# A change to a kernel

A Trainium2 kernel in raw Bass for eight cores. Each change is traced through the code before it is run; then its result is given, and at the end why.

## The inputs

From the reference program:

~~~python
D_MODEL = 1024
BATCH = 8
SEQ = 4096
DEPTH = 2
GRID_W = 64
CTX_LEN = 256
CHUNK = 128
A_HEADS = 4
A_HEAD_DIM = 128
A_W = A_HEADS * A_HEAD_DIM
B_GROUPS = 4
B_GROUP_DIM = 128
B_W = B_GROUPS * B_GROUP_DIM
AB_IN = 3 * A_W + 2 * B_W
AB_OUT = A_W + B_W
C_HEADS = 16
C_KV_HEADS = 4
C_GROUP = C_HEADS // C_KV_HEADS
C_HEAD_DIM = 64
C_Q_W = C_HEADS * C_HEAD_DIM
C_KV_W = C_KV_HEADS * C_HEAD_DIM
C_IN = 2 * C_Q_W + 2 * C_KV_W
WINDOW = 128
Q_BLOCK = 128
ROPE_BASE = 10000.0
NORM_EPS = 1e-6
NEG_INF = -1e30
N_EVEN = (DEPTH + 1) // 2
N_ODD = DEPTH // 2
def setup_inputs(seed: int = 0) -> dict:
    key = jax.random.key(seed)
    ks = jax.random.split(key, 16)
    def nrm(k, shape, s):
        return jax.random.normal(k, shape, jnp.float32) * s
    return {
        'x': nrm(ks[0], (BATCH, SEQ, D_MODEL), 1.0),
        'c': nrm(ks[1], (BATCH, D_MODEL), 1.0),
        'ctx': nrm(ks[2], (BATCH, CTX_LEN, D_MODEL), 1.0),
        'c_ctx': nrm(ks[3], (D_MODEL,), 1.0),
        'norm_g': 1.0 + nrm(ks[4], (DEPTH, D_MODEL), 0.02),
        'ada_w': nrm(ks[5], (DEPTH, D_MODEL, 3 * D_MODEL), 0.5 * D_MODEL ** -0.5),
        'ada_b': nrm(ks[6], (DEPTH, 3 * D_MODEL), 0.02),
        'w_in_ab': nrm(ks[7], (N_EVEN, D_MODEL, AB_IN), D_MODEL ** -0.5),
        'v_norm_g': 1.0 + nrm(ks[8], (N_EVEN, A_W), 0.02),
        'spatial_w': nrm(ks[9], (N_EVEN, A_HEADS, CHUNK, CHUNK), CHUNK ** -0.5),
        'spatial_b': 1.0 + nrm(ks[10], (N_EVEN, A_HEADS, CHUNK), 0.02),
        'w_out_ab': nrm(ks[11], (N_EVEN, AB_OUT, D_MODEL), AB_OUT ** -0.5),
        'w_in_c': nrm(ks[12], (N_ODD, D_MODEL, C_IN), D_MODEL ** -0.5),
        'sink_logit': nrm(ks[13], (N_ODD, C_HEADS), 0.5),
        'w_out_c': nrm(ks[14], (N_ODD, C_Q_W, D_MODEL), C_Q_W ** -0.5),
        'final_g': 1.0 + nrm(ks[15], (D_MODEL,), 0.02),
    }
~~~

## The kernel

This version passes the check below. Parts that the changes do not touch are left out, as marked.

~~~python
import numpy as np
import concourse.bass as bass
import concourse.mybir as mybir
from concourse.bass_utils import run_bass_kernel_spmd
F32 = mybir.dt.float32
BF16 = mybir.dt.bfloat16
AF = mybir.ActivationFunctionType
ALU = mybir.AluOpType
D = 1024
S = 4096
LC = 256
NT = S // 128
EPS = 1e-6
class Count:
# ... lines 15 to 26 left out
    def done(self, name, key):
        return self.step(name, key, 1)
    def landed(self, name, key, slot):
        return self.step(name + str(slot), key, 16)
    def at(self, name, key):
        where, value = self.known.get((name, key), (name, 1))
        return self.sem(where), value
# ... lines 34 to 39 left out
class Banks:
    def __init__(self, nc, known):
# ... lines 42 to 46 left out
        self.full = [nc.alloc_semaphore("full_%d" % i) for i in range(12)]
        self.free = [nc.alloc_semaphore("free_%d" % i) for i in range(12)]
        self.uses = [0] * 12
    def take(self, key, bank):
        n = self.uses[bank]
        self.uses[bank] = n + 1
        self.now[key] = (bank, n)
        return bank, n
    def of(self, key):
        return self.known.get(key, (0, 0))
    def filled(self, key):
        bank, n = self.of(key)
        return self.full[bank], n + 1
    def emptied(self, key):
        bank, n = self.of(key)
        return self.free[bank], n + 1
class Map:
    def __init__(self, nc, lo, size):
        self.nc, self.at, self.end = nc, lo, lo + size
    def t(self, name, shape, dt=F32):
        n = int(np.prod(shape[1:])) * (2 if dt == BF16 else 4)
        off = (self.at + 31) // 32 * 32
        assert off + n <= self.end, (name, off, n, self.end)
        self.at = off + n
        return self.nc.alloc_sbuf_tensor_at("s_" + name, list(shape), dt, offset=off)
    def sub(self, size):
        off = (self.at + 31) // 32 * 32
        assert off + size <= self.end, (off, size, self.end)
        self.at = off + size
        return Map(self.nc, off, size)
    def again(self):
        return Map(self.nc, self.at, self.end - self.at)
def ap(t, off, dims, p0=0, n=128):
    base = 0
    if type(t) is Bank:
        t, base = t.t, t.base
    row = int(np.prod(list(t.shape)[1:]))
    return bass.AP(t, p0 * row + base + off, [[row, n]] + [list(d) for d in dims])
PERM = np.array([p if p < 64 else 191 - p for p in range(128)])
def _tables():
    tb = {}
    tb["ident"] = np.eye(128, dtype=np.float32)
    r2 = np.arange(2)[:, None, None, None]
# ... lines 90 to 115 left out
    kk = np.arange(256)[None, :]
    be = 2 * np.pi * ((nn * kk) % 256) / 256.0
# ... lines 118 to 133 left out
def build(known):
    nc = bass.Bass("TRN2", target_bir_lowering=False)
    C = Count(nc, known[0])
    P = Banks(nc, known[1])
    def din(name, shape):
        return nc.dram_tensor(name, list(shape), F32, kind="ExternalInput")
# ... lines 140 to 150 left out
    d_xb = nc.dram_tensor("xb_scratch", [S, 512], BF16, kind="Internal")
    d_sgb = nc.dram_tensor("sgb_scratch", [128, 4, S], BF16, kind="Internal")
    d_yT = nc.dram_tensor("yT_scratch", [128, 8, S], BF16, kind="Internal")
    d_out = nc.dram_tensor("out", [S, D], F32, kind="ExternalOutput")
    lo = (nc.sbuf_base + 31) // 32 * 32
    M = Map(nc, lo, nc.sbuf_usable_end - lo)
    identF, identB, onesF = M.t("identF", [128, 128]), M.t("identB", [128, 128], BF16), M.t("onesF", [128, 128])
# ... lines 158 to 165 left out
    xd = [M.t("xd%d" % i, [128, D], BF16) for i in range(2)]
# ... lines 167 to 174 left out
    GT = [a.t("GT%d" % g, [128, 32, 128], BF16) for g in range(4)]
    syb = [a.t("syb0", [128, S], BF16)]
# ... lines 177 to 180 left out
    vhc = [a.t("vhc%d" % i, [128, 512], BF16) for i in range(2)]
# ... lines 182 to 194 left out
    winc = ek.again().t("winc", [128, 5, 8, 512], BF16)
# ... lines 196 to 198 left out
    st6 = [r.t("st6_%d" % i, [128, 12]) for i in range(2)]
    r0 = r.again()
    xt = [r.t("xt%d" % i, [128, D]) for i in range(4)]
    xn = [r.t("xn%d" % i, [128, D], BF16) for i in range(4)]
    stg = [r.t("stg%d" % i, [128, D]) for i in range(2)]
    r1 = r.again()
    hT = [r.t("hT%d" % i, [128, 8, 512], BF16) for i in range(2)]
    r2 = r.again()
# ... lines 207 to 210 left out
    ya = [r.t("ya%d" % i, [128, 512], BF16) for i in range(3)]
    sgo = [r.t("sgo%d" % i, [128, 512], BF16) for i in range(3)]
# ... lines 213 to 218 stand in the diff
    awst0 = [b.t("awst%d" % i, [128, 8, 256]) for i in range(4)]
    woutc = wo1
    b = r0.again()
    XR = [b.t("XR%d" % i, [128, 8, 512], BF16) for i in range(3)]
    XR.append(r1.again().t("XR3", [128, 8, 512], BF16))
    b = Map(nc, r1.at + 8192, p1_end - r1.at - 8192)
    TT = [b.t("TT%d" % i, [128, 32, 130], BF16) for i in range(2)]
    syb += [b.t("syb%d" % i, [128, S], BF16) for i in (1, 2)]
    b = r0.again()
# ... lines 228 to 237 stand in the diff
    ogT = [b.t("ogT%d" % i, [128, 8, 128], BF16) for i in range(2)]
    qr = [b.t("qr%d" % i, [128, D], BF16) for i in range(2)]
    on_t = [b.t("on0", [128, 256])]
    assert b.at <= r0.at
    b = wk.again()
    x1t = [b.t("x1t%d" % i, [128, D]) for i in range(6)]
    yTg = [b.t("yTg%d" % i, [128, 8, 256], BF16) for i in range(2)]
    t1 = [b.t("ra%d" % i, [128, 512]) for i in range(2)]
    t2 = [b.t("rb%d" % i, [128, 512]) for i in range(2)]
    b = Map(nc, r1.at, rk.end - r1.at)
# ... lines 248 to 280 stand in the diff
            extra += [("wt", k)] + ([("wlt", k + 2)] if k < 6 else [])
        extra += [("wcl", 0), ("wcl", 1)]
        for i in range(20):
            extra += [("wc", i)] + ([("wcl", i + 2)] if i < 18 else [])
        main = []
        for m in range(8):
            for j in range(4):
# ... lines 288 to 293 stand in the diff
            main.append(("mix", (m, 3)))
        first, rest = main[:24], main[24:]
        out = [("norm", t) for t in range(4)] + [("turn", (0, h)) for h in range(4)] + first
        done = 0
        for i, s_ in enumerate(rest):
            out.append(s_)
# ... lines 300 to 312 stand in the diff
    B_STEPS = (("QK", 0), ("QK", 1), ("PV", 0), ("QK", 2), ("PV", 1), ("QK", 3), ("PV", 2), ("PV", 3), ("ogT", 0),
               ("out", 0), ("fin", 0))
    def steps_3():
        at_a, at_b, out = {}, {}, []
        def a_next(t):
            i = at_a.get(t, 0)
            if 0 <= t < NT and i < len(A_STEPS):
                at_a[t] = i + 1
                out.append((A_STEPS[i], t))
# ... lines 322 to 337 left out
    S1, S2, SL = steps_1(), steps_2(), steps_3()
# ... lines 339 to 364 left out
    rope_n = {}
    for w, k in SL:
# ... lines 367 to 372 stand in the diff
        def take(key, banks=(0, 1, 2, 3, 4, 5), which=0):
            z, n = P.take(key, banks[ring[which] % len(banks)])
            ring[which] += 1
            return z, n
        def ada(l, cb):
            z, n = take(("ada", l, cb))
# ... lines 379 to 384 left out
            i.then_inc(P.full[z], 1)
        def modT_of(l, q, mod):
            z, n = take(("modT", l, q))
            e.wait_ge(*P.emptied(("ada", l, 7)))
# ... lines 389 to 392 left out
            i.then_inc(P.full[z], 1)
        def bcast(key, mod, p0, c0):
            z, n = take(key)
            e.wait_ge(*P.emptied(("ada", key[1], 11)))
            e.wait_ge(*C.at("ones", 0))
            e.wait_ge(P.free[z], n)
            e.matmul(out=P.f[z][:], lhsT=onesF[p0:p0 + 1, :], rhs=mod[p0:p0 + 1, c0:c0 + 512], start=True, stop=True
                     ).then_inc(P.full[z], 1)
# ... lines 401 to 415 left out
        def turn_pair(key, j_of, xs, ks, nt):
            z, n = take(key, (6, 7), 1)
            e.wait_ge(P.free[z], n)
            for i, k in enumerate(ks):
                for j, x_ in enumerate(xs):
                    o = i * nt + j * 128
                    last = e.transpose(out=P.b[z][:, o:o + 128], in_=x_[:, k * 128:(k + 1) * 128], identity=identB[:])
            last.then_inc(P.full[z], 1)
        e.wait_ge(*C.at("ident", 0))
        for cb in range(8):
# ... lines 426 to 435 left out
        for w, k in S1:
# ... lines 437 to 454 left out
            elif w in ("gb", "ga", "u"):
                m, c = k
                blk = {"gb": 4, "ga": 2, "u": 0}[w]
# ... lines 458 to 500 left out
            elif w == "cz":
# ... lines 502 to 508 left out
                i.then_inc(P.full[z], 1)
            elif w == "cf":
# ... lines 511 to 515 left out
                e.matmul(out=P.f[z][:, 0:256], lhsT=fc[:, 256:384], rhs=ZT[k][:, 256:512], start=False, stop=True
                         ).then_inc(P.full[z], 1)
            elif w == "co":
# ... lines 519 to 525 left out
                for kk in range(8):
                    i = e.matmul(out=P.f[z][:], lhsT=yTc[:, kk, j * 128:(j + 1) * 128], rhs=woutc[:, kk, cb * 512:(cb + 1) * 512],
                                 start=kk == 0, stop=kk == 7)
                i.then_inc(P.full[z], 1)
# ... lines 530 to 535 left out
        e.wait_ge(*C.at("tpad", 0))
        for w, (g, i) in S2:
# ... lines 538 to 543 stand in the diff
                        e.wait_ge(*P.emptied(("S1", g, jc)))
            else:
                e.wait_ge(*P.emptied(("M2", g, i)))
            e.wait_ge(P.free[z], n)
            if w == "S1":
                for jj in range(8):
                    for r2 in range(2):
                        r_ = slice(64 * r2, 64 * r2 + 64)
                        i_ = e.matmul(out=P.f[z][:, r2 * 512 + jj * 64:r2 * 512 + (jj + 1) * 64], lhsT=XR[i][r_, jj, g * 128:(g + 1) * 128],
                                      rhs=tab1[r_, i * 8 + jj, :], start=True, stop=True)
            elif w == "M2":
                for s in range(8):
                    i_ = e.matmul(out=P.f[z][:, s * 128:(s + 1) * 128], lhsT=GT[g][:, 8 * i + s, :], rhs=fc[:, 0:128], start=True, stop=True)
            else:
                for s in range(8):
# ... lines 559 to 563 left out
                    i_ = e.matmul(out=P.f[z][64:127, o:o + 128], lhsT=T_[:, sl, 2:65], rhs=tab2[:, t0 + 256:t0 + 384], start=False, stop=True)
            i_.then_inc(P.full[z], 1)
        for i in range(4):
# ... lines 567 to 597 stand in the diff
                    e.wait_ge(*C.at("yl", k))
                if k == 0:
                    e.wait_ge(*C.at("wsx", 7))
                for cb in range(2):
                    z, n = P.take(("op", k, cb), Z[n_z % 2])
                    n_z += 1
                    e.wait_ge(P.free[z], n)
                    for kk in range(8):
                        i = e.matmul(out=P.f[z][:], lhsT=yTg[k // 2 % 2][:, kk, k % 2 * 128:(k % 2 + 1) * 128],
                                     rhs=wout[:, kk, cb * 512:(cb + 1) * 512], start=kk == 0, stop=kk == 7)
                    i.then_inc(P.full[z], 1)
            elif w == "turn":
                z, n = P.take(("lhT", k), X[n_x % 2])
                n_x += 1
                e.wait_ge(*C.at("xnl", k))
# ... lines 613 to 615 left out
                i.then_inc(P.full[z], 1)
            elif w in ("q0", "q1", "kv", "g0", "g1"):
                if w == "q0":
                    e.wait_ge(*P.emptied(("lhT", k)))
                blk = {"q0": 0, "q1": 1, "kv": 2, "g0": 3, "g1": 4}[w]
# ... lines 621 to 625 left out
                i.then_inc(P.full[z], 1)
            elif w == "qk":
# ... lines 628 to 631 left out
                for h in range(16):
                    r0 = 64 * (h // 8)
                    i = e.transpose(out=P.b[z][r0:r0 + 64, (h % 8) * 128:(h % 8 + 1) * 128], in_=qr[k % 2][:, h * 64:(h + 1) * 64],
                                    identity=identB[:])
                i.then_inc(P.full[z], 1)
                z, n = P.take(("kT", k), X[n_x % 2])
# ... lines 638 to 640 left out
                for kh in range(4):
                    i = e.transpose(out=P.b[z][:, kh * 128:(kh + 1) * 128], in_=ap(krd[k % 2], kh * 128, [[1, 128]]), identity=identB[:])
                i.then_inc(P.full[z], 1)
            elif w == "QK":
                t, kh = k
                c4 = 4 * (kh % 2)
                if kh == 0:
                    e.wait_ge(*P.emptied(("qT", t)))
# ... lines 649 to 655 stand in the diff
                    e.wait_ge(P.free[z], n)
                    lhs = kcT[:, kh, idx, :] if kind == "c" else kTd[:, kh, idx, :]
                    e.matmul(out=P.f[z][:], lhsT=lhs, rhs=qT[t % 3][:, c4:c4 + 4, :], start=True, stop=True).then_inc(P.full[z], 1)
            elif w == "PV":
                t, kh = k
                bl = blocks(t)
                z, n = P.take(("pv", t, kh), 6)
# ... lines 663 to 676 left out
                i.then_inc(P.full[z], 1)
            elif w == "ogT":
# ... lines 679 to 685 left out
                i.then_inc(P.full[z], 1)
# ... lines 687 to 697 left out
    def act(e):
# ... lines 699 to 708 left out
        for w, k in S1:
# ... lines 710 to 735 left out
            elif w in ("gx", "gc"):
# ... lines 737 to 742 left out
                e.copy(out=dst[:, cb * 512:(cb + 1) * 512], in_=P.f[z][:]).then_inc(P.free[z], 1)
            elif w in ("cnorm", "cfin"):
# ... lines 745 to 751 left out
                e.activation(out=xd[k][:], in_=cxt[k][:], func=AF.Square, accum_out=ssc[k][:, 0:1]).then_inc(*C.done("sqc", (l, k)))
            elif w == "cxb":
                z, n = P.of((w, k))
                e.wait_ge(*P.filled((w, k)))
                e.copy(out=xbc[k][:], in_=P.f[z][:]).then_inc(P.free[z], 1)
            elif w == "cgb":
                silu((w, k), sgbc[k], 256)
            elif w == "cz":
                z, n = P.of((w, k))
                e.wait_ge(*P.filled((w, k)))
                e.copy(out=ZT[k][:], in_=P.f[z][:]).then_inc(P.free[z], 1)
        for w, (g, i) in S2:
            if w == "S1" and i < 3:
                z, n = P.of((w, g, i))
# ... lines 766 to 771 stand in the diff
                if g >= 2:
                    e.wait_ge(*P.filled(("S2", g - 2, i)))
                e.copy(out=ap(TT[g % 2], 8 * i * 130 + 2, [[130, 8], [1, 128]]), in_=ap(P.f[z], 0, [[128, 8], [1, 128]])
# ... lines 775 to 787 stand in the diff
                e.wait_ge(*P.filled(("kv", k)))
                if k >= 4:
                    e.wait_ge(*P.filled(("pv", k - 3, 3)))
                e.copy(out=ap(Vp, k % NR * 260, [[65, 4], [1, 64]]), in_=ap(P.f[z], 256, [[64, 4], [1, 64]])).then_inc(*C.done("V", k))
            elif w in ("g0", "g1"):
                gb = int(w[1])
                z, n = P.of((w, k))
# ... lines 795 to 799 left out
            elif w == "qk":
# ... lines 801 to 804 left out
                e.copy(out=ap(qT[k % 3], 0, [[1, 1024]]), in_=P.b[z][:]).then_inc(P.free[z], 1)
# ... lines 806 to 821 left out
    def dve(e):
# ... lines 823 to 830 left out
        def ada(l, cb, dst):
# ... lines 832 to 852 left out
        def turned(key, l, xc, dst, ks, nt):
            z, n = P.of(key)
            e.wait_ge(*C.at("mods", (l, xc)))
            e.wait_ge(*P.filled(key))
            for i, k in enumerate(ks):
                o = e.tensor_scalar(out=dst[:, k, 0:nt], in0=P.b[z][:, i * nt:(i + 1) * nt], scalar1=AB[l][:, xc, k:k + 1],
                                    scalar2=AB[l][:, xc, 8 + k:9 + k], op0=ALU.mult, op1=ALU.add)
            o.then_inc(P.free[z], 1)
        def stats(key, tag, s):
            z, n = P.of(key)
            e.wait_ge(*P.filled(key))
            e.bn_stats(out=s[:, 0:6], in_=P.f[z][:]).then_inc(*C.done("bn", tag))
            e.wait_ge(*C.at("bn", tag))
            e.bn_aggr(out=s[:, 6:8], in_=s[:, 0:6]).then_inc(*C.done("ba", tag))
        def centred(key, tag, s, dst):
            z, n = P.of(key)
            e.wait_ge(*C.at("ba", tag))
            e.wait_ge(*C.at("vrs", tag))
            e.tensor_scalar(out=dst[:], in0=P.f[z][:], scalar1=s[:, 6:7], scalar2=s[:, 9:10], op0=ALU.subtract, op1=ALU.mult
                            ).then_inc(P.free[z], 1)
        e.wait_ge(*C.at("ident", 0))
        e.tensor_copy(out=identB[:], in_=identF[:]).then_inc(*C.done("identB", 0))
        e.wait_ge(*C.at("sc", 0))
        scdup_of(0)
        for cb in range(8):
# ... lines 878 to 886 left out
        for w, k in S1:
# ... lines 888 to 957 left out
            elif w == "wo":
                e.wait_ge(*C.at("wsl", k))
                e.wait_ge(*P.emptied(("gc", 0, 1)))
                e.wait_ge(*C.at("tabs", "fc"))
                e.tensor_tensor(out=woutc[:, k, :], in0=stg[k % 2][:], in1=gc0[:], op=ALU.mult).then_inc(*C.done("woutc", k))
            elif w in ("cnorm", "cfin"):
                l = 0 if w == "cnorm" else 1
                e.wait_ge(*C.at("rstdc", (l, k)))
                e.tensor_scalar(out=xd[k][:], in0=cxt[k][:], scalar1=ssc[k][:, 3:4], scalar2=None, op0=ALU.mult
                                ).then_inc(*C.done("xnc", (l, k)))
# ... lines 968 to 975 stand in the diff
                e.wait_ge(*P.filled((w, k)))
                e.tensor_tensor(out=yTc[:, 4 + k, :], in0=P.f[z][:, 0:256], in1=sgbc[k][:], op=ALU.mult).then_inc(P.free[z], 1)
            elif w == "co":
                j, cb = k
                z, n = P.of((w,) + k)
# ... lines 981 to 983 left out
        for w, (g, i) in S2:
            if w == "S1" and i == 3:
                z, n = P.of((w, g, i))
# ... lines 987 to 992 stand in the diff
                if i == 0:
                    e.wait_ge(*C.at("sgl", g))
                e.wait_ge(*P.filled((w, g, i)))
                o = ap(s_, 8 * i, [[64, 64], [1, 8]])
                e.tensor_tensor(out=o, in0=ap(P.f[z], 0, [[1, 64], [128, 8]]), in1=o, op=ALU.mult)
                if i == 0:
                    o = ap(s_, 32, [[64, 64]])
                    e.tensor_tensor(out=o, in0=ap(P.f[z], 64, [[1, 64]]), in1=o, op=ALU.mult)
                f, ns = (1, 7) if i == 0 else (0, 8)
                o = ap(s_, 64 - 8 * i - f, [[64, 64], [-1, ns]])
                e.tensor_tensor(out=o, in0=ap(P.f[z], f * 128 + 64, [[1, 64], [128, ns]]), in1=o, op=ALU.mult).then_inc(P.free[z], 1)
        e.wait_ge(*C.at("consl", 4))
# ... lines 1005 to 1019 stand in the diff
        for w, k in SL:
            if w == "op":
                x_ = x1t[k % 6]
                e.wait_ge(*C.at("xl", ("r", k)))
                for cb in range(2):
                    z, n = P.of(("op", k, cb))
# ... lines 1026 to 1028 left out
            elif w == "norm":
# ... lines 1030 to 1032 left out
                e.scalar_tensor_tensor(out=junk[:], in0=x_[:], scalar=1.0, in1=x_[:], op0=ALU.mult, op1=ALU.mult,
# ... lines 1034 to 1037 left out
                e.scalar_tensor_tensor(out=xnl[k % 2][:], in0=x_[:], scalar=s[:, 3:4], in1=Arow1[:],
                                       op0=ALU.mult, op1=ALU.mult).then_inc(*C.done("xnl", k))
# ... lines 1040 to 1046 stand in the diff
                r = rope_n[w, k]
                nh = 4 if w == "kv" else 8
                z, n = P.of((w, k))
# ... lines 1050 to 1061 left out
            elif w in ("g0", "g1"):
                gb = int(w[1])
                z, n = P.of((w, k))
                s_ = sg1[k % 3][:, gb * 512:(gb + 1) * 512]
                e.wait_ge(*C.at("tanh", (gb, k)))
                e.scalar_tensor_tensor(out=s_, in0=s_, scalar=1.0, in1=P.f[z][:], op0=ALU.add, op1=ALU.mult).then_inc(P.free[z], 1)
            elif w == "qk":
                z, n = P.of(("kT", k))
                e.wait_ge(*P.filled(("kT", k)))
# ... lines 1071 to 1118 left out
    def pool(e):
# ... lines 1120 to 1125 left out
        def vrstd(tag, s):
            e.wait_ge(*C.at("ba", tag))
            e.tensor_scalar(out=s[:, 8:9], in0=s[:, 7:8], scalar1=EPS, scalar2=None, op0=ALU.add).then_inc(*C.done("vms", tag))
            e.wait_ge(*C.at("vms", tag))
            e.tensor_tensor(out=s[:, 9:10], in0=s[:, 8:9], in1=mhalf[:, 0:1], op=ALU.pow).then_inc(*C.done("vrs", tag))
# ... lines 1131 to 1133 left out
        for w, k in S1:
# ... lines 1135 to 1150 left out
                e.tensor_tensor(out=yTc[:, k, :], in0=svt[svt_of[w, k] % 2][:, 0:256], in1=usc[k % 2][:], op=ALU.mult
                                ).then_inc(*C.done("ym", (w, k)))
# ... lines 1153 to 1159 stand in the diff
                    e.tensor_copy(out=ap(tab1, 0, [[1, 2048]]), in_=ap(awst0[2], 0, [[1, 2048]])).then_inc(*C.done("tabs", k))
                elif k == "tabc":
# ... lines 1162 to 1165 left out
            elif w == "wo":
                e.wait_ge(*C.at("wsl", k))
                e.wait_ge(*P.emptied(("gx", 0, 1)))
                e.wait_ge(*P.filled(("ada", 0, 11)))
                e.tensor_tensor(out=wout[:, k, :], in0=stg[k % 2][:], in1=gx0[:], op=ALU.mult).then_inc(*C.done("wsx", k))
            elif w == "wt":
                e.wait_ge(*C.at("wsl", 8 + k))
                e.wait_ge(*P.emptied(("gx", 1, 1)))
                e.wait_ge(*P.filled(("co", 1, 1)))
                e.tensor_tensor(out=wo1[:, k, :], in0=stg[k % 2][:], in1=gx1[:], op=ALU.mult).then_inc(*C.done("wot", k))
            elif w == "wc":
# ... lines 1177 to 1183 stand in the diff
        e.wait_ge(*C.at("ym", ("mix", (7, 3))))
        for j in range(29, 32):
# ... lines 1186 to 1200 stand in the diff
            if w == "norm":
                rstd("rstd", ("l", k), ss[k % 4], "sqd")
            elif w in ("q0", "q1", "kv"):
                r = rope_n[w, k]
# ... lines 1205 to 1211 stand in the diff
                    last = ("qT", k - 2) if k >= 2 else None
                e.wait_ge(*P.emptied((w, k)))
                if last is not None:
                    e.wait_ge(*P.filled(last))
# ... lines 1216 to 1226 left out
            elif w == "PV":
                t, kh = k
                e.wait_ge(*P.emptied(("pv", t, kh)))
                if kh == 0:
                    e.wait_ge(*P.emptied(("g0", t)))
                    e.wait_ge(*P.emptied(("g1", t)))
# ... lines 1233 to 1238 left out
    def sp(e):
        def ada_load(l, cb, n):
            e.dma_start(out=ap(awst_[l][cb % n], 0, [[1, 2048]]), in_=d_ada_w.ap()[l, :, cb * 2048:(cb + 1) * 2048]
                        ).then_inc(*C.landed("aw", (l, cb), cb % n))
# ... lines 1243 to 1247 left out
        def win_load(i):
            blk, kh = WIN0[i]
# ... lines 1250 to 1258 left out
        e.dma_start(out=identF[:], in_=d_ident.ap()).then_inc(*C.landed("ident", 0, 0))
        for cb in range(4):
            ada_load(0, cb, 4)
        e.dma_start(out=ng[:], in_=d_ng.ap()).then_inc(*C.landed("consp", 0, 0))
        for t in range(4):
            x_load(t)
        e.dma_start(out=swf[:].rearrange("p (h q) -> p h q", h=4), in_=d_sw.ap().rearrange("h q p -> q h p")
                    ).then_inc(*C.landed("consp", 1, 0))
        e.dma_start(out=vgT[:], in_=d_vg.ap()).then_inc(*C.landed("consp", 2, 0))
        e.dma_start(out=sbB[:], in_=bass.AP(d_sb, 0, [[0, 128], [1, 512]])).then_inc(*C.landed("consp", 3, 0))
        for cb in range(4, 8):
            e.wait_ge(*P.filled(("ada", 0, cb - 4)))
# ... lines 1271 to 1273 left out
        for j in range(2):
            e.dma_start(out=cxt[j][:], in_=d_ctx.ap()[j * 128:(j + 1) * 128, :]).then_inc(*C.landed("cxl", j, j))
        for w, k in S1:
# ... lines 1277 to 1283 left out
            elif w == "xb":
                e.wait_ge(*P.emptied((w, k)))
                e.dma_start(out=d_xb.ap()[k * 128:(k + 1) * 128, :], in_=xbo[k % 3][:]).then_inc(*C.landed("stx", k, k % 3))
            elif w == "gb":
                i = 4 * k[0] + k[1]
                e.wait_ge(*P.emptied((w,) + k))
                e.dma_start(out=d_sgb.ap()[:, k[1], k[0] * 512:(k[0] + 1) * 512], in_=sgo[i % 3][:]).then_inc(*C.landed("sts", i, i % 3))
            elif w == "mix":
# ... lines 1292 to 1297 stand in the diff
                    e.dma_start(out=ap(awst0[2], 0, [[1, 2048]]), in_=d_tab1.ap()).then_inc(*C.landed("wl", k, 2))
                elif k == "tabc":
                    e.wait_ge(*C.at("wcasta", WIN0[8]))
                    e.dma_start(out=ap(awst0[0], 0, [[1, 1024]]), in_=d_tabc.ap()).then_inc(*C.landed("wl", k, 0))
                else:
                    e.wait_ge(*C.at("wcastd", WIN0[7]))
                    e.dma_start(out=ap(awst0[3], 0, [[1, 768]]), in_=d_tab2.ap()).then_inc(*C.landed("wl", "tabii", 3))
                    e.dma_start(out=ap(awst0[3], 768, [[1, 384]]), in_=d_fc.ap()).then_inc(*C.landed("wl", k, 3))
            elif w == "adal":
# ... lines 1307 to 1309 left out
                elif cb < 2:
                    e.wait_ge(*C.at("xnc", (1, 1)))
                else:
                    e.wait_ge(*P.filled(("ada", 1, cb - 2)))
                ada_load(l, cb, 4 if l == 0 else 2)
            elif w in ("wol", "wlt", "wcl"):
                i = k + {"wol": 0, "wlt": 8, "wcl": 16}[w]
                if 2 <= i < 10:
                    e.wait_ge(*C.at("wsx", i - 2))
                    e.wait_ge(*C.at("woutc", i - 2))
# ... lines 1320 to 1337 stand in the diff
        for c in range(4):
            e.wait_ge(*P.filled(("u", 7, c)))
        e.wait_ge(*P.emptied(("mix", 7, 3)))
        for g in range(3):
            e.dma_start(out=syb[g][:], in_=d_sgb.ap()[:, g, :]).then_inc(*C.landed("sgl", g, g))
        for jc in range(4):
            e.wait_ge(*P.filled(("S1", 3, jc)))
        e.wait_ge(*C.at("wca", 19))
        e.dma_start(out=cosT[:], in_=d_cos.ap()).then_inc(*C.landed("consl", 0, 0))
        e.dma_start(out=sinT[:], in_=d_sin.ap()).then_inc(*C.landed("consl", 1, 0))
        e.dma_start(out=maskf[:], in_=d_mask.ap()).then_inc(*C.landed("consl", 2, 0))
        e.dma_start(out=esink[:], in_=bass.AP(d_sink, 0, [[0, 128], [1, 16]])).then_inc(*C.landed("consl", 3, 0))
        e.dma_start(out=fg[:], in_=bass.AP(d_fg, 0, [[0, 128], [1, D]])).then_inc(*C.landed("consl", 4, 0))
# ... lines 1351 to 1361 stand in the diff
                    e.wait_ge(*C.at("stx", ("o", k - 6)))
                e.dma_start(out=x1t[k % 6][:], in_=d_x.ap()[k * 128:(k + 1) * 128, :]).then_inc(*C.landed("xl", ("r", k), k % 6))
# ... lines 1364 to 1369 stand in the diff
                e.wait_ge(*C.at("fin", t))
                e.dma_start(out=d_out.ap()[t * 128:(t + 1) * 128, :], in_=x1t[t % 6][:]).then_inc(*C.landed("stx", ("o", t), t % 6))
        for t in range(NT - 6, NT):
            e.wait_ge(*C.at("stx", ("o", t)))
# ... lines 1374 to 1384 left out
def host_inputs(inputs):
# ... lines 1386 to 1389 left out
    x, c, ctx, c_ctx = f(inputs["x"]), f(inputs["c"]), f(inputs["ctx"]), f(inputs["c_ctx"])
# ... lines 1391 to 1422 left out
~~~

## The check

Each version is built for the chip and then run in the instruction-level simulator with its race detector on. The run must end, and the outputs must be finite and agree with the reference within bounds. A version can fail by a data race, a semaphore race, a deadlock, NaN or inf, wrong values, a read of memory that it has not written, or a refusal by the build. The simulator fills memory that was never written with NaN and refuses most reads of bytes that still belong to an earlier tile.

## Change 1, to the kernel above

~~~diff
--- before.py
+++ after.py
@@ -213,6 +213,7 @@
     xbo = [r.t("xbo%d" % i, [128, 512], BF16) for i in range(3)]
     p1_end = r.at
     usc = [r.t("usc%d" % i, [128, 256]) for i in range(2)]
+    st6c = [r.t("st6c%d" % i, [128, 12]) for i in range(2)]
     b = r2.again()
     mod0, swf = b.t("mod0", [128, 2048]), b.t("swf", [128, 512])
     b = Map(nc, wo_at, 32768)
@@ -228,10 +229,11 @@
     cosT, sinT = b.t("cosT", [128, NT * 64]), b.t("sinT", [128, NT * 64])
     fg, esink, maskb = b.t("fg", [128, D]), b.t("esink", [128, 16]), b.t("maskb", [128, 256], BF16)
     maskf = b.again().t("maskf", [128, 256])
-    junk = b.t("junk", [128, D], BF16)
-    xnl = [b.t("xnl%d" % i, [128, D], BF16) for i in range(2)]
+    xnl = [b.t("xnl0", [128, D], BF16)]
+    b = Map(nc, r1.at - 8192, 8192)
+    hTd = b.again().t("hTd", [128, 8, 256], BF16)
     og = [b.t("og%d" % i, [128, D], BF16) for i in range(2)]
-    assert b.at <= r1.at
+    kcT, Vc = b.t("kcT", [128, 4, 2, 128], BF16), b.t("Vc", [128, 2, 4, 65], BF16)
     b = Map(nc, xd_at, 4096)
     krd = [b.t("krd%d" % i, [128, 4, 2, 64], BF16) for i in range(2)]
     b = rk.again()
@@ -248,33 +250,32 @@
     NR = 4
     PT = [b.t("PT%d" % i, [128, 512], BF16) for i in range(12)]
     kTd, Vp = b.t("kTd", [128, 4, NR, 128], BF16), b.t("Vp", [128, NR, 4, 65], BF16)
-    kcT, Vc = b.t("kcT", [128, 4, 2, 128], BF16), b.t("Vc", [128, 2, 4, 65], BF16)
+    xnl.append(b.t("xnl1", [128, D], BF16))
     qT = [b.t("qT%d" % i, [128, 8, 128], BF16) for i in range(3)]
     sg1 = [b.t("sgl%d" % i, [128, D]) for i in range(3)]
-    hTl_at = (b.at + 31) // 32 * 32
     hT1 = [b.t("hTl%d" % i, [128, 8, 128], BF16) for i in range(2)]
-    on_t.append(b.t("on1", [128, 256]))
     den = [b.t("den%d" % i, [128, 8]) for i in range(2)]
-    hTd = Map(nc, hTl_at, 4096).t("hTd", [128, 8, 256], BF16)
+    junk = b.t("junk", [128, D], BF16)
+    on_t.append(Map(nc, r1.at - 1024, 1024).t("on1", [128, 256]))
     awst_, scd_, adab_ = (awst0, awst1), (scdup0, scdup1), (adab0, adab1)
     def steps_1():
         extra = [("tabl", "tabc"), ("tabl", "tabi"), ("tabl", "fc")] + [("adal", (0, cb)) for cb in (9,)]
         extra += [("tab", "tabc"), ("adal", (0, 8)), ("tab", "tabi"), ("adal", (0, 10)), ("tab", "fc"), ("adal", (0, 11))]
-        for cb in (8, 9, 10, 11):
-            extra += [("ada", (0, cb))]
-        extra += [("gx", (0, 0)), ("gx", (0, 1)), ("gc", (0, 0)), ("gc", (0, 1)), ("wol", 0), ("wol", 1)]
         ctx = [("cnorm", 0), ("cnorm", 1), ("cturn", 0), ("cturn", 1), ("cxb", 0), ("cxb", 1), ("cv", 0), ("cv", 1)]
         ctx += [("cgb", g) for g in range(4)]
         for h in range(4):
             ctx += [("cga", h), ("cu", h), ("cmix", h), ("cz", h)]
         ctx += [("cf", g) for g in range(4)]
+        extra += ctx[:12] + [("ada", (0, cb)) for cb in (8, 9, 10, 11)]
+        extra += [("gx", (0, 0)), ("gx", (0, 1)), ("gc", (0, 0)), ("gc", (0, 1)), ("wol", 0), ("wol", 1)]
+        ctx = ctx[12:]
         for k in range(8):
-            extra += ctx[4 * k:4 * k + 2] + [("wo", k)] + ctx[4 * k + 2:4 * k + 4] + ([("wol", k + 2)] if k < 6 else [])
+            extra += ctx[3 * k:3 * k + 1] + [("wo", k)] + ctx[3 * k + 1:3 * k + 3] + ([("wol", k + 2)] if k < 6 else [])
         for j in range(2):
             extra += [("co", (j, 0)), ("co", (j, 1)), ("cfin", j)]
         extra += [("adal", (1, 0)), ("adal", (1, 1))]
         for cb in range(12):
-            extra += [("ada", (1, cb))] + ([("adal", (1, cb + 2))] if cb < 10 else [])
+            extra += [("ada", (1, cb)), ("", 0)] + ([("adal", (1, cb + 2)), ("", 0)] if cb < 10 else [])
         extra += [("wlt", 0), ("wlt", 1), ("modT", (1, 0)), ("modT", (1, 1)), ("modT", (1, 2)), ("modT", (1, 3))]
         extra += [("gx", (1, 0)), ("gx", (1, 1)), ("ar", (1, 0)), ("ar", (1, 1))]
         for k in range(8):
@@ -288,6 +289,8 @@
                 main += [("xb", 4 * m + j)] + ([("norm", 4 * m + 4 + j)] if m < 7 else [])
             for j in range(4):
                 main += [("v", 4 * m + j), ("gb", (m, j))]
+            if m == 7:
+                main += [("xrl", jc) for jc in range(4)]
             for h in range(4):
                 main += [("ga", (m, h)), ("u", (m, h))] + ([("turn", (m + 1, h))] if m < 7 else [])
                 main += [("mix", (m, h - 1))] if h else []
@@ -300,13 +303,14 @@
             upto = (i + 1) * len(extra) // (len(rest) - 12)
             out += extra[done:upto]
             done = max(done, upto)
-        return out + extra[done:]
+        return [s_ for s_ in out + extra[done:] if s_[0] != ""]
     def steps_2():
         out = [("S1", (0, i)) for i in range(4)]
         for g in range(5):
             for i in range(4):
                 out += ([("S2", (g - 1, i))] if g > 0 else []) + ([("M2", (g, i))] if g < 4 else [])
                 out += [("S1", (g + 1, i))] if g < 3 else []
+                out += [(("dturn", (i, 0)) if i < 2 else ("dkv", (i - 2, 0)))] if g == 1 else [("dkT", (i, 0))] if g == 2 and i < 2 else []
         return out
     ORDER = "lbAbbAbbpAbbAbAaobAnb"
     A_STEPS = ("load", "op", "norm", "turn", "q0", "q1", "kv", "g0", "g1", "qk")
@@ -367,6 +371,7 @@
         if w in ("q0", "q1", "kv"):
             rope_n[w, k] = len(rope_n)
     rope_at = {v: k for k, v in rope_n.items()}
+    WIN1 = [(blk, q) for blk in (2, 0, 1, 3, 4) for q in range(4)]
     WIN0 = [(blk, kh) for blk in (3, 1, 4, 2, 0) for kh in range(2)]
     def pe(e):
         ring = [0, 0, 0]
@@ -538,6 +543,33 @@
             z, n = take((w, g, i), (8, 9, 10, 11), 2)
             if w == "S1":
                 e.wait_ge(*C.at("xrl", i))
+            elif w == "dturn":
+                e.wait_ge(*C.at("xnc", (1, 1)))
+                e.wait_ge(P.free[z], n)
+                for c in range(4):
+                    for j in range(2):
+                        o = c * 256 + j * 128
+                        i_ = e.transpose(out=P.b[z][:, o:o + 128], in_=xd[j][:, (4 * g + c) * 128:(4 * g + c + 1) * 128], identity=identB[:])
+                i_.then_inc(P.full[z], 1)
+                continue
+            elif w == "dkv":
+                if g == 0:
+                    e.wait_ge(*P.emptied(("dturn", 0, 0)))
+                    e.wait_ge(*P.emptied(("dturn", 1, 0)))
+                    e.wait_ge(*C.at("wca", 3))
+                e.wait_ge(P.free[z], n)
+                for kk in range(8):
+                    i_ = e.matmul(out=P.f[z][:, 0:512], lhsT=hTd[:, kk, g * 128:(g + 1) * 128], rhs=winc[:, 2, kk, :],
+                                  start=kk == 0, stop=kk == 7)
+                i_.then_inc(P.full[z], 1)
+                continue
+            elif w == "dkT":
+                e.wait_ge(*C.at("kd", g))
+                e.wait_ge(P.free[z], n)
+                for kh in range(4):
+                    i_ = e.transpose(out=P.b[z][:, kh * 128:(kh + 1) * 128], in_=ap(krd[g], kh * 128, [[1, 128]]), identity=identB[:])
+                i_.then_inc(P.full[z], 1)
+                continue
             elif w == "M2":
                 if i == 0:
                     for jc in range(4):
@@ -567,31 +599,7 @@
             e.wait_ge(*P.emptied(("S2", 3, i)))
         Z, X, SC = (0, 1), (5, 7), (2, 3, 4)
         n_z = n_x = n_s = 0
-        for i in range(2):
-            z, n = P.take(("dturn", i), X[i])
-            e.wait_ge(*C.at("xnc", (1, 1)))
-            e.wait_ge(P.free[z], n)
-            for c in range(4):
-                for j in range(2):
-                    o = c * 256 + j * 128
-                    i_ = e.transpose(out=P.b[z][:, o:o + 128], in_=xd[j][:, (4 * i + c) * 128:(4 * i + c + 1) * 128], identity=identB[:])
-            i_.then_inc(P.full[z], 1)
-        for j in range(2):
-            z, n = P.take(("dkv", j), Z[j])
-            if j == 0:
-                e.wait_ge(*P.emptied(("dturn", 0)))
-                e.wait_ge(*P.emptied(("dturn", 1)))
-                e.wait_ge(*C.at("wca", 19))
-            e.wait_ge(P.free[z], n)
-            for kk in range(8):
-                i_ = e.matmul(out=P.f[z][:], lhsT=hTd[:, kk, j * 128:(j + 1) * 128], rhs=winc[:, 2, kk, :], start=kk == 0, stop=kk == 7)
-            i_.then_inc(P.full[z], 1)
-            z, n = P.take(("dkT", j), X[j])
-            e.wait_ge(*C.at("kd", j))
-            e.wait_ge(P.free[z], n)
-            for kh in range(4):
-                i_ = e.transpose(out=P.b[z][:, kh * 128:(kh + 1) * 128], in_=ap(krd[j], kh * 128, [[1, 128]]), identity=identB[:])
-            i_.then_inc(P.full[z], 1)
+        e.wait_ge(*C.at("wca", 19))
         for w, k in SL:
             if w == "op":
                 if k % 2 == 0:
@@ -649,7 +657,7 @@
                     e.wait_ge(*P.emptied(("kT", min(t + 1, NT - 1))))
                     if t == 0:
                         for j in range(2):
-                            e.wait_ge(*P.emptied(("dkT", j)))
+                            e.wait_ge(*P.emptied(("dkT", j, 0)))
                 for bi, (kind, idx, mk) in enumerate(blocks(t)):
                     z, n = P.take(("s", t, kh, bi), SC[n_s % 3])
                     n_s += 1
@@ -766,6 +774,14 @@
                 e.wait_ge(*P.filled((w, g, i)))
                 e.copy(out=ap(GT[g], 8 * i, [[32, 2], [64, 64], [1, 8]]), in_=ap(P.f[z], 0, [[512, 2], [1, 64], [64, 8]])
                        ).then_inc(P.free[z], 1)
+            elif w == "dkv":
+                z, n = P.of((w, g, i))
+                e.wait_ge(*C.at("kd", g))
+                e.copy(out=ap(Vc, g * 260, [[65, 4], [1, 64]]), in_=ap(P.f[z], 256, [[64, 4], [1, 64]])).then_inc(P.free[z], 1)
+            elif w == "dkT":
+                z, n = P.of((w, g, i))
+                e.wait_ge(*P.filled((w, g, i)))
+                e.copy(out=ap(kcT, g * 128, [[256, 4], [1, 128]]), in_=ap(P.b[z], 0, [[128, 4], [1, 128]])).then_inc(P.free[z], 1)
             elif w == "M2":
                 z, n = P.of((w, g, i))
                 e.wait_ge(*P.filled((w, g, i)))
@@ -775,13 +791,6 @@
                        ).then_inc(P.free[z], 1)
         e.wait_ge(*C.at("consl", 4))
         e.activation(out=esink[:], in_=esink[:], func=AF.Exp).then_inc(*C.done("esx", 0))
-        for j in range(2):
-            z, n = P.of(("dkv", j))
-            e.wait_ge(*C.at("kd", j))
-            e.copy(out=ap(Vc, j * 260, [[65, 4], [1, 64]]), in_=ap(P.f[z], 256, [[64, 4], [1, 64]])).then_inc(P.free[z], 1)
-            z, n = P.of(("dkT", j))
-            e.wait_ge(*P.filled(("dkT", j)))
-            e.copy(out=ap(kcT, j * 128, [[256, 4], [1, 128]]), in_=ap(P.b[z], 0, [[128, 4], [1, 128]])).then_inc(P.free[z], 1)
         for w, k in SL:
             if w == "kv":
                 z, n = P.of(("kv", k))
@@ -968,8 +977,8 @@
             elif w == "cturn":
                 turned((w, k), 0, 1, hTc, range(4 * k, 4 * k + 4), 256)
             elif w == "cv":
-                stats((w, k), (w, k), st6[k % 2])
-                centred((w, k), (w, k), st6[k % 2], vhc[k])
+                stats((w, k), (w, k), st6c[k])
+                centred((w, k), (w, k), st6c[k], vhc[k])
             elif w == "cf":
                 z, n = P.of((w, k))
                 e.wait_ge(*P.emptied(("cgb", k)))
@@ -987,6 +996,16 @@
                 e.wait_ge(*P.filled((w, g, i)))
                 e.tensor_copy(out=ap(GT[g], 8 * i, [[32, 2], [64, 64], [1, 8]]), in_=ap(P.f[z], 0, [[512, 2], [1, 64], [64, 8]])
                               ).then_inc(P.free[z], 1)
+            elif w == "dturn":
+                if g == 0:
+                    e.wait_ge(*C.at("wca", 19))
+                turned((w, g, i), 1, 1, hTd, range(4 * g, 4 * g + 4), 256)
+            elif w == "dkv":
+                z, n = P.of((w, g, i))
+                e.wait_ge(*P.filled((w, g, i)))
+                e.wait_ge(*C.at("kone", 0))
+                e.tensor_copy(out=ap(krd[g], 0, [[320, 2], [128, 2], [1, 64]]), in_=ap(P.f[z], 0, [[128, 2], [64, 2], [1, 64]])
+                              ).then_inc(*C.done("kd", g))
             elif w == "S2":
                 z, n = P.of((w, g, i))
                 s_ = syb[g % 3]
@@ -1005,15 +1024,7 @@
         e.tensor_copy(out=maskb[:], in_=maskf[:]).then_inc(*C.done("maskc", 0))
         e.wait_ge(*C.at("esx", 0))
         e.tensor_scalar(out=esink[:], in0=esink[:], scalar1=2.0, scalar2=None, op0=ALU.mult).then_inc(*C.done("sink", 0))
-        e.wait_ge(*C.at("syl", 3))
-        for i in range(2):
-            turned(("dturn", i), 1, 1, hTd, range(4 * i, 4 * i + 4), 256)
-        for j in range(2):
-            z, n = P.of(("dkv", j))
-            e.wait_ge(*P.filled(("dkv", j)))
-            e.wait_ge(*C.at("vone", 0))
-            e.tensor_copy(out=ap(krd[j], 0, [[320, 2], [128, 2], [1, 64]]), in_=ap(P.f[z], 0, [[128, 2], [64, 2], [1, 64]])
-                          ).then_inc(*C.done("kd", j))
+        e.wait_ge(*C.at("syl", 4))
         e.wait_ge(*P.emptied(("ar", 1, 1)))
         e.wait_ge(*C.at("sink", 0))
         e.wait_ge(*C.at("maskc", 0))
@@ -1040,7 +1051,7 @@
             elif w == "turn":
                 z, n = P.of(("lhT", k))
                 e.wait_ge(*P.filled(("lhT", k)))
-                e.wait_ge(*(P.filled(("g1", k - 2)) if k >= 2 else P.filled(("dkv", 1))))
+                e.wait_ge(*(P.filled(("g1", k - 2)) if k >= 2 else P.filled(("dkv", 1, 0))))
                 e.tensor_tensor(out=ap(hT1[k % 2], 0, [[128, 8], [1, 128]]), in0=ap(P.b[z], 0, [[128, 8], [1, 128]]),
                                 in1=ap(AB[1], 8, [[1, 8], [0, 128]]), op=ALU.add).then_inc(P.free[z], 1)
             elif w in ("q0", "q1", "kv"):
@@ -1153,7 +1164,7 @@
             elif w in ("cnorm", "cfin"):
                 rstd("rstdc", (0 if w == "cnorm" else 1, k), ssc[k], "sqc")
             elif w == "cv":
-                vrstd((w, k), st6[k % 2])
+                vrstd((w, k), st6c[k])
             elif w == "tab":
                 e.wait_ge(*C.at("wl", k))
                 if k == "tabi":
@@ -1177,7 +1188,8 @@
                 e.wait_ge(*C.at("wsl", 16 + k))
                 if k == 0:
                     e.wait_ge(*P.filled(("ar", 1, 1)))
-                e.tensor_copy(out=ap(winc, k * 1024, [[1, 1024]]), in_=stg[k % 2][:]).then_inc(*C.done("wca", k))
+                blk, q = WIN1[k]
+                e.tensor_copy(out=ap(winc, blk * 4096 + q * 1024, [[1, 1024]]), in_=stg[k % 2][:]).then_inc(*C.done("wca", k))
         e.wait_ge(*P.emptied(("mix", 7, 3)))
         e.wait_ge(*C.at("sts", 31))
         e.wait_ge(*C.at("stx", 31))
@@ -1186,15 +1198,15 @@
             e.wait_ge(*C.at("sty", j))
         e.memset(ap(TT[0], 0, [[130, 32], [1, 2]]), 0.0)
         e.memset(ap(TT[1], 0, [[130, 32], [1, 2]]), 0.0).then_inc(*C.done("tpad", 0))
-        for i in range(4):
-            e.wait_ge(*P.filled(("S2", 3, i)))
-        e.wait_ge(*C.at("syl", 3))
-        e.wait_ge(*P.filled(("dturn", 1)))
-        e.memset(Vp[:], 1.0)
+        e.wait_ge(*P.filled(("dturn", 1, 0)))
         e.memset(Vc[:], 1.0)
         for kk in krd:
             i = e.memset(kk[:], 0.0)
-        i.then_inc(*C.done("vone", 0))
+        i.then_inc(*C.done("kone", 0))
+        for i in range(4):
+            e.wait_ge(*P.filled(("S2", 3, i)))
+        e.wait_ge(*C.at("syl", 4))
+        e.memset(Vp[:], 1.0).then_inc(*C.done("vone", 0))
         e.wait_ge(*C.at("vone", 0))
         e.wait_ge(*C.at("maskc", 0))
         for w, k in SL:
@@ -1205,7 +1217,7 @@
                 if w == "kv":
                     dims = [[128, 2], [64, 2], [1, 64]]
                     o_ = ap(krd[k % 2], 0, [[320, 2], [128, 2], [1, 64]])
-                    last = ("kT", k - 2) if k >= 2 else ("dkT", k)
+                    last = ("kT", k - 2) if k >= 2 else ("dkT", k, 0)
                 else:
                     dims = [[64, 8], [1, 64]]
                     o_ = ap(qr[k % 2], int(w[1]) * 512, dims)
@@ -1292,6 +1304,16 @@
                 i = 4 * k[0] + k[1]
                 e.wait_ge(*C.at("ym", (w, k)))
                 e.dma_start(out=d_yT.ap()[:, k[1], k[0] * 512:(k[0] + 1) * 512], in_=ya[i % 3][:]).then_inc(*C.landed("sty", i, i % 3))
+            elif w == "xrl":
+                if k == 0:
+                    for j in range(29, 32):
+                        e.wait_ge(*C.at("stx", j))
+                    e.wait_ge(*P.filled(("turn", 7, 3)))
+                if k == 3:
+                    e.wait_ge(*P.filled(("u", 6, 3)))
+                for r2 in range(2):
+                    e.dma_start(out=ap(XR[k], 0, [[1, 4096]], 64 * r2, 64),
+                                in_=bass.AP(d_xb, (32 * r2 + 8 * k) * 512, [[64 * 512, 64], [1, 4096]])).then_inc(*C.landed("xrl", k, k))
             elif w == "tabl":
                 if k == "tabi":
                     e.wait_ge(*C.at("wcasta", WIN0[6]))
@@ -1320,18 +1342,10 @@
                 elif i >= 10:
                     e.wait_ge(*(C.at("wot", i - 10) if i < 18 else C.at("wca", i - 18)))
                 src = (d_wout0, d_wout1, d_win1)[("wol", "wlt", "wcl").index(w)]
-                e.dma_start(out=stg[i % 2][:], in_=src.ap()[:, k * 1024:(k + 1) * 1024]).then_inc(*C.landed("wsl", i, i % 2))
+                o = k * 1024 if w != "wcl" else WIN1[k][0] * 4096 + WIN1[k][1] * 1024
+                e.dma_start(out=stg[i % 2][:], in_=src.ap()[:, o:o + 1024]).then_inc(*C.landed("wsl", i, i % 2))
                 if w == "wlt" and k == 0:
                     e.dma_start(out=Arow1[:], in_=bass.AP(d_ngrow, D, [[0, 128], [1, D]])).then_inc(*C.landed("gbl", 0, 0))
-        for j in range(29, 32):
-            e.wait_ge(*C.at("stx", j))
-        e.wait_ge(*P.filled(("turn", 7, 3)))
-        for jc in range(4):
-            if jc == 3:
-                e.wait_ge(*P.filled(("u", 6, 3)))
-            for r2 in range(2):
-                e.dma_start(out=ap(XR[jc], 0, [[1, 4096]], 64 * r2, 64),
-                            in_=bass.AP(d_xb, (32 * r2 + 8 * jc) * 512, [[64 * 512, 64], [1, 4096]])).then_inc(*C.landed("xrl", jc, jc))
         for j in range(29, 32):
             e.wait_ge(*C.at("sts", j))
             e.wait_ge(*C.at("sty", j))
@@ -1351,11 +1365,16 @@
         for g in range(4):
             for i in range(4):
                 e.wait_ge(*P.emptied(("S2", g, i)))
+            if g == 3:
+                e.dma_start(out=d_yT.ap()[:, 7, 0:512], in_=syb[0][:, 0:512]).then_inc(*C.landed("syl", 4, 1))
+                e.dma_start(out=d_yT.ap()[:, 7, 512:], in_=syb[0][:, 512:]).then_inc(*C.landed("syl", 3, 0))
+                continue
             e.dma_start(out=d_yT.ap()[:, 4 + g, :], in_=syb[g % 3][:]).then_inc(*C.landed("syl", g, 0))
             if g == 0:
                 e.wait_ge(*C.at("syl", 0))
                 e.dma_start(out=syb[0][:], in_=d_sgb.ap()[:, 3, :]).then_inc(*C.landed("sgl", 3, 0))
-        e.wait_ge(*C.at("syl", 3))
+        e.wait_ge(*C.at("syl", 2))
+        e.wait_ge(*C.at("syl", 4))
         for w, k in SL:
             if w == "load":
                 if k >= 6:
@@ -1364,6 +1383,8 @@
                 if k % 2 == 0:
                     if k >= 4:
                         e.wait_ge(*P.filled(("op", k - 3, 1)))
+                    if k == 4:
+                        e.wait_ge(*C.at("syl", 3))
                     e.dma_start(out=yTg[k // 2 % 2][:], in_=d_yT.ap()[:, :, k * 128:(k + 2) * 128]).then_inc(*C.landed("yl", k, k // 2 % 2))
             elif w == "fin":
                 t = k[0]
~~~

### Trace

1. The diff, in order.
 - `st6c` is added past `p1_end`.
 - `junk` and `xnl1` move behind `Vp`/`den`; `xnl0` stays. `hTd`, `og`, `kcT`, `Vc` go into the 8192 bytes below `r1.at`; `on1` goes to `r1.at - 1024`.
 - `steps_1` is reordered, with `("", 0)` fillers and `xrl` entries; `steps_2` gains `dturn`, `dkv`, `dkT`.
 - `WIN1` reorders the `winc` chunks.
 - PE, ACT and DVE handle the three context steps inside S2 on banks 8 to 11.
 - Pool splits its memsets into `kone` and `vone`.
 - SP loads `XR` inside S1, splits the last `syb` store into `syl` 4 (slot 1) and `syl` 3 (slot 0), and waits for `syl` 2 and 4 before SL, with `syl` 3 at `k == 4`.

2. XR loads. XR0 to XR2 are 3 x 8192 = 24576 bytes, exactly `xt` (16384) plus `xn` (8192). SP waits for `stx` 29..31 and `filled(("turn", 7, 3))`, so the last read of `xn` is over. XR3 covers `hT[0]`; m = 7 uses `hT[1]`, and `filled(("u", 6, 3))` is waited. The steps waited for precede the `xrl` entries in the list, so no cycle arises here.

3. Weights. `WIN1[0..3]` is block 2, q 0..3, so `blk * 4096 + q * 1024` fills `winc[:, 2]` fully before `wca` 3. `wcl` uses the same offset on the DRAM side. PE later waits for `wca` 19 before SL. Closed.

4. Context steps. Could the S2 queues lock? Pool sets `kone` after `filled(("dturn", 1, 0))`; DVE waits for `kone`, then sets `kd`; ACT waits for `kd`, copies V and frees the bank; `dkT` on PE comes a group later. `dturn` on DVE waits for `wca` 19, which Pool reaches before S2 begins through `tpad`. `hTd` lies over `stg0`, and `wca` 19 stands behind its last read. The chain has no cycle. The K and V reads share one PSUM bank but are ordered by `kd`.

5. Bytes below `r1.at`. `st6` ends 16 past a 32-byte boundary, `xt` is aligned up, and all later sizes are multiples of 32, so `r1.at` is aligned. `og` is 2 x 2048, at -8192..-4096. `kcT` is 4*2*128*2 = 2048, at -4096..-2048. `Vc` is 2*4*65*2 = 1040, at -2048..-1008. `on1` is 256*4 = 1024, at -1024..0. The ranges -1024..-1008 overlap: 16 bytes, `Vc` elements 512..519, that is `Vc[:, 1, 3, 57:65]`, the ones column included. Each `assert` in `Map` sees only its own map, so no `assert` refuses this.

6. Does that overlap race? The lines that write `on_t` are left out. Pool waits for `emptied(("pv", t, kh))` in its PV step, and bank 6 is the only PV bank, with waits on its free count presumably in the left-out lines. That suggests the write of `on1` for kh 1 comes before the PV read for kh 3, and on a chip the damage is to values: fp32 `on` bits read as bf16. Low mantissa halves have an all-ones bf16 exponent about once in 256, so inf or NaN is likely over 128 partitions, four such elements and 32 tiles. This is a fault whose first effect needs PV of tile 0.

7. The `syl` semaphores. `landed(name, key, slot)` steps `name + str(slot)` by 16. In slot 0 the order is `syl` 0 (16), 1 (32), 2 (48), 3 (64). `syl` 4 alone is in slot 1 (16).

 SP runs: g = 0 stores and waits for 16; g = 1 issues toward 32; g = 2 issues toward 48; g = 3 issues `syl` 4 on slot 1 and then `syl` 3 on slot 0. Only afterwards come `e.wait_ge(*C.at("syl", 2))`, value 48 on `syl0`, and `syl` 4.

 Is the value 48 met only by stores 0 to 2? At that wait stores 1, 2 and 3 may all be in flight on `syl0`. Store 3 contributes up to 16. For example store 1 complete (32), store 2 with 8 engines done and store 3 with 8 done gives 48 while half of store 2 is still reading `syb[2]`.

8. Could something between close it? The waits between the stores are `emptied(("S2", g, i))`, which say that DVE wrote `syb`, nothing of the stores. Issue on one SP queue does not help: the Trainium skill's DMA page says completion is not FIFO per issuing engine, and that two DMAs in flight on one semaphore can satisfy a wait before the earlier one has landed. On HWDGE the issuing sequencer even writes 16 - k at once when fewer engines are used. Before the change the only later wait was for `syl` 3, the full 64, which no mixture can fake. The later `syl` 3 wait at `k == 4` is sound; the wait for 48 is not.

9. What leans on that wait? DVE and Pool now wait for `syl` 4 alone, in place of `syl` 3. TT starts at r1.at+8192, each 8320 bytes, so `syb1` is 24832..33024 and `syb2` 33024..41216 past `r1.at`. The new map gives PT 12288, `kTd` to 16384, `Vp` to 18464, `xnl1` to 20512, `qT` to 26656, `sg1` to 38944 and `hT1` to 43040. So `qT2`, `sg1` and `hT1` lie over `syb1` and `syb2`. Their writes reach the end of stores 1 and 2 through SP's waits for `syl` 2 and `syl` 4 and then the `yl` loads. The loads of `d_yT` also need stores 1 and 2 done.

10. Remaining places. `maskf` overlays `xnl0`, but DVE waits for `maskc` before SL. The r0 map totals 16384+4096+64+512+2048 = 23104, under 24576. `st6c` is local to `cv`. The key renames match: `("dkT", j, 0)` in PE and Pool, `("dkv", 1, 0)` in DVE.

11. Forecast. Two faults stand. The wait for `syl` 2 after `syl` 3 has been issued on the same semaphore exists on every schedule and is met before SL starts. The overlap of `Vc` with `on1` by 16 bytes would on a chip spoil attention values, probably with NaN or inf, but later, at PV. The semaphore race is expected to be reported first.

Verdict before the run: it fails with a semaphore race (chance of passing: 4 in 100).

### Result

The version failed with a semaphore race.

~~~text
SemaphoreRace: SP (I-736) waits for semaphore $171 syl0 >= 48, which can be met by SP (I-724) (incremented it to 32), SP (I-729) (incremented it to 48) and also by SP (I-729) (incremented it to 48), SP (I-735) (incremented it to 64): on hardware the wait may pass after either.
~~~

## Trying a fix

Step 7 found it: I-724, I-729 and I-735 are the `syl` 1, 2 and 3 stores on `syl0`; I-736 waits for 48. Wait before the `g == 3` stores, so `syl` 4 also covers `syb[1]` and `syb[2]`. Step 5's `on1` overlap needs other bytes.

~~~diff
--- before.py
+++ after.py
@@ -257,5 +257,5 @@
     den = [b.t("den%d" % i, [128, 8]) for i in range(2)]
     junk = b.t("junk", [128, D], BF16)
-    on_t.append(Map(nc, r1.at - 1024, 1024).t("on1", [128, 256]))
+    on_t.append(Map(nc, r1.at - 9216, 1024).t("on1", [128, 256]))
     awst_, scd_, adab_ = (awst0, awst1), (scdup0, scdup1), (adab0, adab1)
     def steps_1():
@@ -1367,4 +1367,5 @@
                 e.wait_ge(*P.emptied(("S2", g, i)))
             if g == 3:
+                e.wait_ge(*C.at("syl", 2))
                 e.dma_start(out=d_yT.ap()[:, 7, 0:512], in_=syb[0][:, 0:512]).then_inc(*C.landed("syl", 4, 1))
                 e.dma_start(out=d_yT.ap()[:, 7, 512:], in_=syb[0][:, 512:]).then_inc(*C.landed("syl", 3, 0))
@@ -1374,5 +1375,4 @@
                 e.wait_ge(*C.at("syl", 0))
                 e.dma_start(out=syb[0][:], in_=d_sgb.ap()[:, 3, :]).then_inc(*C.landed("sgl", 3, 0))
-        e.wait_ge(*C.at("syl", 2))
         e.wait_ge(*C.at("syl", 4))
         for w, k in SL:
~~~

When `syl0` is waited for 48, store 3 is not issued, so only stores 0 to 2 can supply it; no semaphore is added. `on1` now takes 23552..24576 of the `r0` map, past the end of `xnl0` at 23104 and below `hTd` and `og`. No wait cycle arises. The main risk is store 3, still reading `syb[0]` as SL starts: tiles whose places are left out may lie over it. Chance of passing: 77 in 100.

The patched version passed the check.

The passed check confirms that the wait for 48 is now sound and that the repaired kernel ends with right values. It was not run on a chip. The patch cures the race; it gives up the overlap of the `g == 3` stores with stores 1 and 2. By the printed code a slot of its own for `syl` 3 would have kept that, since the wait for 48 would then count every store on `syl0`; no run tested it. The new place of `on1` is right by the printed offsets, but no run tested that hunk alone. No race on `syb[0]` was reported.

## Why change 1 failed

The rule is that of the Trainium skill's DMA page: when two DMAs in flight share a semaphore, increments of the later one can meet the wait meant for the earlier one. Before the change, every wait on `syl0` asked for all that had been issued on it: `syl` 0 right after store 0, and `syl` 3, the full 64, after the last store.

The trace in hindsight. The forecast was right: the semaphore race was reported first. Step 7 decided it, and step 8 holds too; in step 9 `syb1` at 24832..33024 and `syb2` to 41216 recount correctly.

Step 5's second fault is real in the printed offsets: `Vc` ends at -1008 and `on1` starts at -1024. The patched version does not have it, since `on1` moved to 9216 bytes below `r1.at`. No run shows what the overlap would have done; step 6 rested on the left-out lines that write `on_t`, as it says, and its NaN estimate stays untested.

Step 1's "`xnl0` stays" holds for its map only. By the printed sizes it moves down 2048 bytes, from 23104 to 21056 in the `r0` map, the place that `junk` had; this has no part in the failure.

To carry over. When a change leaves a wait asking for less than all the increments on a semaphore, check each increment that the wait does not count: one that is ordered after the wait, or after the increments that the wait counts, does no harm. Here store 3 was ordered after neither.
